# A change to a kernel

A Trainium2 kernel in raw Bass. Each change is traced through the code before it is run; then its result is given, and at the end why.

## The inputs

From the reference program:

~~~python
D_MODEL = 1024
BATCH = 1
SEQ = 256
DEPTH = 1
PLE_DIM = 256
HEAD_DIM = 64
A_Q_HEADS = 8
A_KV_HEADS = 2
A_GROUP = A_Q_HEADS // A_KV_HEADS
A_WINDOW = 128
B_HEADS = 8
B_PATTERNS = ((128, 1), (512, 4), (2048, 16))
N_HEADS_TOTAL = A_Q_HEADS + B_HEADS
A_Q = A_Q_HEADS * HEAD_DIM
A_KV = A_KV_HEADS * HEAD_DIM
B_W = B_HEADS * HEAD_DIM
D_IN = A_Q + 2 * A_KV + 3 * B_W
D_MIX = A_Q + B_W
D_FF = 2816
NUM_BUCKETS = 32
MAX_DISTANCE = 2048
BLOCK = 128
EPS = 1e-6
NEG_INF = -1e30
DEPTH_2 = 2
CTX_LEN = 256
GRID_W = 64
N_HEADS = 8
N_KV_HEADS = 2
KV_GROUP = N_HEADS // N_KV_HEADS
HEAD_DIM_2 = 128
ATTN_WIDTH = N_HEADS * HEAD_DIM_2
KV_WIDTH = N_KV_HEADS * HEAD_DIM_2
ROPE_AXIS_DIM = HEAD_DIM_2 // 2
ROPE_THETA = 10000.0
Q_BLOCK = 128
HYENA_WIDTH = D_MODEL // 2
HYENA_PROJ = 3 * HYENA_WIDTH
SHORT_CONV = 3
FILTER_EMB = 33
FILTER_BANDS = (FILTER_EMB - 1) // 2
FILTER_HIDDEN = 64
FILTER_OUT_GAIN = 0.05
DECAY_TARGET = 1e-2
FAST_DECAY_PCT = 0.3
SLOW_DECAY_PCT = 1.5
def setup_inputs(seed=0):
    out = dict(first_inputs(seed))
    for name, value in second_inputs(seed + 1).items():
        if name != "x":
            out[name + "_2"] = value
    return out
def setup_inputs(seed=0):
    import zlib
    import numpy as np
    out = dict(_drawn_inputs(seed))
    spreads = {}
    factors = {'sinks': 8.0,
     'ffn2_post_g': 3.675,
     'ple_pre_g': 4.846,
     'ctx_2': 3.844,
     'b_mod_2': 4.042,
     'q_norm_2': 8.0,
     'k_norm_2': 8.0,
     'conv_b_2': 8.0,
     'filt_freq_2': 3.848}
    for name, (base, spread) in spreads.items():
        noise = np.random.default_rng([zlib.crc32(name.encode()), seed]).standard_normal(out[name].shape)
        drawn = base * np.exp(spread * noise) if base else spread * noise
        out[name] = jnp.asarray(drawn.astype(out[name].dtype))
    for name, factor in factors.items():
        out[name] = (out[name] * factor).astype(out[name].dtype)
    return out
~~~

## The kernel

This version passes the check below. Parts that the changes do not touch are left out, as marked.

~~~python
from contextlib import ExitStack
import numpy as np
import concourse.bass as bass
from concourse import mybir
F32 = mybir.dt.float32
F32R = mybir.dt.float32r
ALU = mybir.AluOpType
ACT = mybir.ActivationFunctionType
AX = mybir.AxisListType
P = 128
D = 1024
KT = D // P
# ... lines 13 to 96 left out
    at, used = {}, []
# ... lines 98 to 104 left out
PAR_AT, PAR_USED = param_rows()
# ... lines 106 to 117 left out
def lin(i, step, const):
    return const if i is None else i * step + const
# ... lines 120 to 133 left out
def two_blocks_kernel(nc, d):
    with ExitStack() as ctx:
        sems = {}
        def S(name):
            if name not in sems:
                sems[name] = ctx.enter_context(nc.semaphore(name))
            return sems[name]
        K = 1024
        slab = 207 * K + 768
        nc.alloc_sbuf_tensor("slab", [P, slab // 4], F32)
        base = nc.sbuf_base - slab
        def at(name, shape, off, dt=F32):
            assert off + 4 * int(np.prod(shape[1:])) <= slab, name
            return nc.alloc_sbuf_tensor_at(name, shape, dt, offset=base + off)
        X = at("X", [P, KT, TB], 0)
        RAW = at("RAW", [P, RING, CH], 16 * K)
        WHI = at("WHI", [P, RING, CH], 40 * K, F32R)
        WLO = at("WLO", [P, RING, CH], 64 * K, F32R)
        AHI1, ALO1 = at("AHI1", [P, KT, TX], 88 * K, F32R), at("ALO1", [P, KT, TX], 104 * K, F32R)
        AHI2, ALO2 = at("AHI2", [P, KT, TB], 88 * K, F32R), at("ALO2", [P, KT, TB], 104 * K, F32R)
        BIAS = [at("BIAS0", [P, 8, TX], 96 * K), at("BIAS1", [P, 8, TX], 112 * K)]
        SHI1, SLO1 = at("SHI1", [P, RING, 2, TX], 120 * K, F32R), at("SLO1", [P, RING, 2, TX], 132 * K, F32R)
        SHI2, SLO2 = at("SHI2", [P, RING, 2, TB], 120 * K, F32R), at("SLO2", [P, RING, 2, TB], 132 * K, F32R)
        REL, ONEHOT = at("REL", [NBKT, 16], 126 * K), at("ONEHOT", [NBKT, 384], 127 * K)
        MASK, EXT = at("MASK", [16, 384], 138 * K), at("EXT", [16, 384], 140 * K)
        PHI, PLO = at("PHI", [P, 2, TX], 130 * K, F32R), at("PLO", [P, 2, TX], 142 * K, F32R)
        DFT = at("DFT", [P, 2, 2, TB], 120 * K)
        IDFT = at("IDFT", [P, CTILES, TX], 128 * K)
        KR = at("KR", [P, 2, 2, TX], 132 * K)
        KIZ = at("KIZ", [P, 2, 2, TX], 136 * K)
        KRX = at("KRX", [P, 2, TX], 140 * K)
        ROT = at("ROT", [P, P], 142 * K)
        HHI, HLO = at("HHI", [P, HT, TB], 120 * K, F32R), at("HLO", [P, HT, TB], 132 * K, F32R)
        A = 144 * K
        XS, CS, PST = at("XS", [P, 2, D], A), at("CS", [P, 2, D], A + 8 * K), at("PST", [P, 2, TX], A + 16 * K)
        GS = at("GS", [P, 4, P], A + 18 * K)
        HB1, HB2 = at("HB1", [P, FT, TX], A), at("HB2", [P, FT, TB], A)
        MRAW, MLO = at("MRAW", [P, RING, CH // 2], A + 24 * K), at("MLO", [P, RING, CH // 2], A + 24 * K, F32R)
        MHI = at("MHI", [P, RING, CH // 2], A + 36 * K, F32R)
        MROW = at("MROW", [4, 2 * P], 129 * K)
        SQ1, SQ2 = at("SQ1", [P, KT, TX], A), at("SQ2", [P, KT, TB], A)
        FB, TU = at("FB", [P, KT, TX], A + 8 * K), at("TU", [P, KT, TX], A + 16 * K)
        PG = at("PG", [P, KT, TX], A + 16 * K)
        Z = at("Z", [P, 18, TX], A)
        VT1 = at("VT1", [P, 10, P], A + 18 * K)
        KS = at("KS", [P, TX], A + 23 * K)
        SB1 = [at(f"SB1{i}", [P, 4, TX], A + (24 + 6 * i) * K) for i in range(2)]
        SB0 = [at(f"SB0{i}", [P, 4, P], A + (28 + 6 * i) * K) for i in range(2)]
        PT1 = [at(f"PT1{i}", [P, 4, 3 * P], A + (36 + 6 * i) * K) for i in range(2)]
        QKV = at("QKV", [P, 12, TB], A)
        VT2 = at("VT2", [P, 8, P], A + 24 * K)
        HSQ = at("HSQ", [P, 2, TB], 192 * K)
        PB = at("PB", [P, 2, 2, TB], A + 32 * K)
        PT2 = at("PT2", [P, 2, 4, TX], A + 40 * K)
        BR = at("BR", [P, 2, TX], 196 * K)
        ROPE = at("ROPE", [P, 2, TX], 198 * K)
        FW4, DEC = at("FW4", [FH, 2 * HW], A + 36 * K), at("DEC", [P, 2, HW], A + 32 * K)
        HF = at("HF", [P, 2, 2, HW], A + 40 * K)
        ZF = at("ZF", [FE, TX], 192 * K)
        FW = [at(f"FW{i}", [FE if i == 0 else FH, FH], 193 * K + 256 * i) for i in range(3)]
        FU = at("FU", [FH, 4, TX], A + 24 * K)
        HA = at("HA", [FH, 3, TX], A + 28 * K)
        HY = at("HY", [P, 12, TB], A + 24 * K)
        YS = at("YS", [P, 2, CTILES, TX], A + 32 * K)
        VTT = at("VTT", [P, 2, HW], 124 * K)
        A2HI, A2LO = at("A2HI", [P, KT, TB], A + 16 * K, F32R), at("A2LO", [P, KT, TB], A + 32 * K, F32R)
        MG = at("MG", [P, KT, TB], A)
        YF, OUTS = at("YF", [P, KT, TX], A + 16 * K), at("OUTS", [P, 2, D], A + 24 * K)
        GU = at("GU", [P, RING, 2, TX], 192 * K)
        SIL = at("SIL", [P, RING, TB], 192 * K)
        SG = at("SG", [P, 2, 2, TB], 192 * K)
        YT1, YT2 = at("YT1", [P, 2, 2, TX], 192 * K), at("YT2", [P, 2, 2, TX], 196 * K)
        P32 = at("P32", [P, 2, TX], 198 * K)
# ... lines 207 to 212 stand in the diff
            small[0] += (4 * int(np.prod(shape[1:])) + 31) // 32 * 32
            return t
        MOD = sm("MOD", [P, 2, 48, 2])
        GM = sm("GM", [P, 2, 2, 8, 2])
        HG = sm("HG", [P, 2, 8])
        SC = sm("SC", [P, 8, 2])
        SCR = at("SCR", [P, 8, 4], small[0], F32R)
        small[0] += 128
        MSUM = sm("MSUM", [P, 48, 4])
        STD, RC = sm("STD", [P, 40]), sm("RC", [P, 40])
        NM, SMX, RS = sm("NM", [P, 2, 8]), sm("SMX", [P, 2, 8]), sm("RS", [P, 2, 8])
        SINK, SE = sm("SINK", [P, 2, 8]), sm("SE", [P, 2, 8])
        EPSC = sm("EPSC", [P, 2])
        PS = ctx.enter_context(nc.psum_tensor("PS", [P, 8, 512], F32))
        bias_rows = nc.dram_tensor("bias_rows", (16, 384), F32).ap()
        def par(name, first=0, n=1):
            g, row, rows = PAR_AT[name]
            return PAR[:, g, row + first:row + first + n]
        def over_tokens(ap, n):
            return ap.unsqueeze(2).broadcast_to([P, ap.shape[1], n])
        def over_tiles(ap, n):
            return ap.unsqueeze(1).broadcast_to([P, n, ap.shape[1]])
        def ring1(j):
            return PS[:, 4 + j % 3, :].rearrange("p (t n) -> p t n", t=2)
        def projected(b):
            return PS[:, (5, 6, 7, 4)[b], :].rearrange("p (t n) -> p t n", t=2)
        def ringp(j):
            return PS[:, j % 3, :].rearrange("p (t n) -> p t n", t=2)
        def ring2(j, n):
            s = 2 * (j % 3)
            return PS[:, s:s + 2, :] if n == TB else PS[:, s, :].rearrange("p (t n) -> p t n", t=2)
        def acc(m, n):
            return PS[:, m, :] if n == TB else PS[:, m // 2, m % 2 * TX:m % 2 * TX + TX]
        def stat_row(n_norm, t):
            return PS[:, STAT_BANK[n_norm], 0:P * t]
        def load_rows(eng, name):
            g, row, rows = PAR_AT[name]
            src = d[name]
            dims = " ".join("abc"[:len(src.shape)])
            flat = src.rearrange(f"{dims} -> ({dims})") if len(src.shape) > 1 else src
            width = FH if g == 3 else P
            eng.dma_start(GS[row:row + rows, g, 0:width], flat.rearrange("(r n) -> r n", n=width)).then_inc(S(f"in_par{g}"), 16)
        block = ctx.enter_context(nc.Block())
        @block.sync
        def _(sp):
            def load(i, c, src, dst, half=lambda ap, t: ap[:, t * (ap.shape[1] // 2):(t + 1) * (ap.shape[1] // 2), :]):
                if c >= RING:
                    sp.wait_ge(S("lo_done"), lin(i, 3, c - RING + 1))
                for t in range(2):
                    sp.dma_start(half(dst(RAW[:, c % RING, :]), t), half(src, t)).then_inc(S(f"raw{c % RING}"), 16)
            def cols(w, n_first, k=KT, width=2 * P):
                return w.rearrange("(k p) n -> p k n", p=P)[:, :, bass.ds(n_first, width)]
            def by_k(k):
                return lambda r: r.rearrange("p (k n) -> p k n", k=k)
            def mod_load(layer, i, half):
                if half < 0:
                    return
                t = 2 * MODC * layer + half
                if t >= RING:
                    if half == 0:
                        sp.wait_ge(S("act_lo"), 3 * KT)
                    sp.wait_ge(S("mod_used"), lin(i, 6, t - RING + 1))
                k = 4 * (half % 2)
                src = cols(d["w_mod_2"][layer], lin(i, 3 * 2 * P, half // 2 * 2 * P))[:, k:k + 4, :]
                sp.dma_start(MRAW[:, t % RING, :].rearrange("p (k n) -> p k n", k=4), src)\
                  .then_inc(S(f"mod_raw{t % RING}"), 16)
            def gate_up(stage, w, layer=None):
                view = w.rearrange("(k p) (t n) -> p k t n", p=P, t=2)
                def body(i, j, c):
                    if c == 1:
# ... lines 283 to 285 left out
                    if layer == 0 and i is None and j == 1:
                        sp.dma_start(PST[:, :, :], d["p"][0, 0].rearrange("(t p) n -> p t n", p=P)).then_inc(S("in_p"), 16)
                        sp.dma_start(CS[:, :, :], d["ctx_2"][0].rearrange("(t p) n -> p t n", p=P)).then_inc(S("in_ctx"), 16)
                    if layer is not None:
# ... lines 290 to 292 left out
            def down(stage, w, layer=None):
                view = w.rearrange("(k p) n -> p k n", p=P)
                def body(i, j, c):
                    load(i, c, view[:, bass.ds(lin(i, 6, 2 * j), 2), :], by_k(2))
                    if layer is not None and i is None and j < 3:
# ... lines 298 to 315 left out
            sp.dma_start(IDENT[:, :], d["ident"]).then_inc(S("in_ident"), 16)
# ... lines 317 to 353 left out
        def _(pool):
# ... lines 355 to 400 left out
            for layer in range(2):
                ctx_over_rms(2 * layer)
                pool.wait_ge(S(f"tables{layer}"), 160)
                for r, j in enumerate((8, 0, 2, 4, 6)):
                    pool.wait_ge(S("h_rot"), 5 * layer + r + 1)
                    pool.tensor_tensor(QKV[:, j:j + 2, 0:TX], QKV[:, j:j + 2, 0:TX], over_tiles(ROPE[:, 0, :], 2), ALU.mult)\
# ... lines 407 to 410 left out
        def _(act):
# ... lines 412 to 440 left out
            def down(stage, inst, hb, shi, n):
                def body(i, j, c):
                    mods = inst < 2 and i is None
# ... lines 444 to 448 left out
                    if i is not None or j + AHEAD < FT // 2:
# ... lines 450 to 468 left out
            def silus1(stage, inst, pre):
                if inst == 0:
                    mod_hi(0, None, 0)
                def body(i, j, c):
                    if i is None and j == FT - 1:
# ... lines 474 to 482 left out
                    if i is None and j == 0:
# ... lines 484 to 487 left out
                    if inst == 0 and i is None and j == 0:
# ... lines 489 to 507 left out
            for inst, (pre, post) in enumerate(((0, 1), (4, 5))):
# ... lines 509 to 517 left out
                def project(i, j, c):
                    split_w(i, c + AHEAD)
                    if i is None and j == 0:
# ... lines 521 to 598 left out
            for layer in range(2):
# ... lines 600 to 721 left out
                def silus2(i, j, c):
                    if i is None and j == FT - 1:
# ... lines 724 to 737 left out
        def _(dve):
# ... lines 739 to 758 left out
            def down(stage, inst, hb, shi, slo, n):
                def body(i, j, c):
                    mods = inst < 2 and i is None and j < MODC - FT
# ... lines 762 to 764 left out
                    if i is not None or j + AHEAD < FT // 2:
# ... lines 766 to 788 left out
            dve.memset(ONES[:, :], 1.0).then_inc(S("const"), 1)
# ... lines 790 to 820 left out
            for inst, (pre, post) in enumerate(((0, 1), (4, 5))):
                f = f"ffn{inst + 1}"
                def hidden1(i, j, c):
                    if i is None and j == FT - 1:
                        first_hidden(inst, HB1, SHI1, SLO1, TX)
                    if i is None and j == 0:
# ... lines 827 to 833 left out
                    if i is None and j == 0:
                        norm_row(pre, 2)
                    dve.wait_ge(S("pe_done"), lin(i, 3, c + 1))
                    dve.tensor_tensor(GU[:, j % RING, :, :], ring1(j), over_tiles(RT[:, 0:TX], 2), ALU.mult)\
# ... lines 838 to 842 left out
                    if inst == 0 and i is None:
# ... lines 844 to 864 left out
                def z_tiles(i, j, c):
                    split_w(i, c + AHEAD)
                    if i is None and j == 0:
                        norm_row(2, 2)
                    dve.wait_ge(S("pe_done"), lin(i, 3, c + 1))
                    dve.tensor_tensor(GU[:, j % RING, :, :], ring1(j), over_tiles(RT[:, 0:TX], 2), ALU.mult)\
                       .then_inc(S("zt"), 1)
                    dve.wait_ge(S("zt"), lin(i, 6, 2 * j + 1))
                    g, row, _ = PAR_AT["b_in"]
# ... lines 874 to 888 left out
                def score_maxima(g):
# ... lines 890 to 901 left out
                    sinks = over_tiles(SINK[:, 1, 4 * g:4 * g + 4], 2)
# ... lines 903 to 955 left out
            for j in range(4):
# ... lines 957 to 964 left out
                dve.tensor_tensor(GU[:, j % RING, :, :], ringp(j), over_tiles(RT[:, 0:TX], 2), ALU.mult).then_inc(S("pg"), 1)
# ... lines 966 to 1002 left out
            for layer in range(2):
# ... lines 1004 to 1044 left out
                def rotated(r, tile):
# ... lines 1046 to 1048 left out
                    dve.tensor_tensor(BR[:, :, :], PS[:, 7, :].rearrange("p (t n) -> p t n", t=2), over_tiles(ROPE[:, 1, :], 2),
# ... lines 1050 to 1210 left out
                def hidden2(i, j, c):
                    if i is None and j == FT - 1:
# ... lines 1213 to 1231 left out
        def _(pe):
            def product(out, whi, wlo, xhi, xlo, first, last, shared=False):
                pe.matmul(out, whi, xhi, start=first, stop=False, skip_group_check=shared)
                pe.matmul(out, whi, xlo, start=False, stop=False, skip_group_check=shared)
                return pe.matmul(out, wlo, xhi, start=False, stop=last, skip_group_check=shared)
            def weights(c, t, k, width):
                a = k * width + t * P
                return WHI[:, c % RING, a:a + P], WLO[:, c % RING, a:a + P]
            def chunk_ready(i, c):
                pe.wait_ge(S("lo_done"), lin(i, 3, c + 1))
            def by_columns(i, c, outs, hi, lo, n, k_tiles=KT, width=2 * P, ready=None, turn=None):
                chunk_ready(i, c)
                for t, out in enumerate(outs):
                    if turn and t:
                        mod_row_ready(*turn)
                    for k in range(k_tiles):
                        if turn and t and k == 1:
                            mod_turn()
                        if ready and t == 0:
                            ready(k)
                        last = product(out, *weights(c, t, k, width), hi[:, k, 0:n], lo[:, k, 0:n], k == 0, k == k_tiles - 1)
                last.then_inc(S("pe_done"), 1)
            def by_halves(c, outs, hi, lo, x_lo, ctx_lo):
                chunk_ready(None, c)
                for half, (sem, before) in enumerate((x_lo, ctx_lo)):
                    g = slice(TX * half, TX * half + TX)
                    for t, out in enumerate(outs):
                        for k in range(KT):
                            if t == 0:
                                pe.wait_ge(S(sem), before + k + 1)
                            last = product(out[:, g], *weights(c, t, k, 2 * P), hi[:, k, g], lo[:, k, g],
                                           half == 0 and k == 0, k == KT - 1, shared=True)
                last.then_inc(S("pe_done"), 1)
            def down(stage, inst, shi, slo, n):
                def body(i, j, c):
                    chunk_ready(i, c)
                    pe.wait_ge(S("hs_lo"), lin(i, 3, FT // 2 * inst + j + 1))
                    end = i is None and j == FT // 2 - 1
                    for m in range(KT):
                        if m == KT // 2 and inst < 2 and i is None and j <= MODC - FT:
                            mod_row_ready(inst, None, FT + j - 1)
                            mod_turn()
                        for kk in range(2):
                            start = i is None and j == 0 and kk == 0 and (n == TB or m % 2 == 0)
                            last = product(acc(m, n), *weights(c, m, kk, D), shi[:, j % RING, kk, 0:n],
                                           slo[:, j % RING, kk, 0:n], start, end and kk == 1, shared=True)
                    last.then_inc(S("pe_done"), 1)
                    if stage in ("ffn1_dn", "ffn2_dn") and i is None and j < MODC - FT:
                        modulation(inst, None, FT + j)
                steps(pe, stage, body, tail=2)
            def mod_row_ready(layer, i, g):
                pe.wait_ge(S("mod_row"), lin(i, 3, MODC * layer + g + 1))
            def mod_turn():
                for t in range(2):
                    last = pe.transpose(PS[:, 7, 4 * t:4 * t + 4], MROW[:, t * P:t * P + P], IDENT[0:4, 0:4])
                last.then_inc(S("mod_tr"), 1)
            def modulation(layer, i, g):
                if g:
                    pe.wait_ge(S("mod_col"), lin(i, 3, MODC * layer + g))
                for hh in range(2):
                    t = 2 * (MODC * layer + g) + hh
                    pe.wait_ge(S("mod_lo"), lin(i, 6, t + 1))
                    for kk in range(4):
                        k = 4 * hh + kk
                        for w in (MHI, MLO):
                            last = pe.matmul(PS[0:4, 7, TX:TB], SCR[:, k, :], w[:, t % RING, kk * 2 * P:kk * 2 * P + 2 * P],
                                             start=k == 0 and w is MHI, stop=k == KT - 1 and w is MLO)
                    last.then_inc(S("mod_used"), 1)
            def norm_sums(n_norm, t, src):
                for k in range(KT):
                    pe.wait_ge(S("n_sq"), KT * n_norm + k + 1)
                    last = pe.matmul(stat_row(n_norm, t), ONES[:, :], src[:, k, 0:P * t], start=k == 0, stop=k == KT - 1)
                last.then_inc(S("n_ss"), 1)
# ... lines 1305 to 1310 stand in the diff
            pe.wait_ge(S("in_x"), 16)
            for b in range(4):
                for k in (2 * b, 2 * b + 1):
                    for t in range(2):
                        last = pe.transpose(PS[:, b, k % 2 * TX + t * P:k % 2 * TX + t * P + P], XS[:, t, k * P:k * P + P], IDENT[:, :])
                last.then_inc(S("tr_x"), 1)
            for n, g in enumerate((0, 2)):
                rows = PAR_USED[g]
                pe.wait_ge(S(f"in_par{g}"), 16 * sum(at[0] == g for at in PAR_AT.values()))
                pe.transpose(PS[:, 4 + n, 0:rows], GS[0:rows, g, :], IDENT[0:rows, 0:rows]).then_inc(S("tr_par"), 1)
            pe.wait_ge(S("const"), 3)
            def later_parameters():
                for n, g in enumerate((1, 3)):
                    rows = PAR_USED[g]
                    pe.wait_ge(S(f"in_par{g}"), 16 * sum(at[0] == g for at in PAR_AT.values()))
                    last = pe.transpose(PS[:, 1, n * P:n * P + rows], GS[0:rows, g, :], IDENT[0:rows, 0:rows])
                last.then_inc(S("tr_par"), 1)
                pe.wait_ge(S("in_p"), 16)
                for k in range(2):
                    for t in range(2):
                        last = pe.transpose(PS[:, 2, k * TX + t * P:k * TX + t * P + P], PST[:, t, k * P:k * P + P], IDENT[:, :])
                last.then_inc(S("tr_p"), 1)
                pe.wait_ge(S("in_bias"), 48)
                pe.matmul(PS[0:16, 3, 0:384], REL[:, :], ONEHOT[:, :], start=True, stop=True).then_inc(S("mm_ext"), 1)
            def context():
                pe.wait_ge(S("in_ctx"), 16)
                pe.wait_ge(S("n_std"), 1)
                pe.wait_ge(S("par_ev"), 4)
                pe.wait_ge(S("p_ev"), 1)
                pe.wait_ge(S("ext_ev"), 1)
                for b in range(4):
                    for k in (2 * b, 2 * b + 1):
                        for t in range(2):
                            last = pe.transpose(PS[:, b, k % 2 * TX + t * P:k % 2 * TX + t * P + P], CS[:, t, k * P:k * P + P],
                                                IDENT[:, :])
                    last.then_inc(S("tr_c"), 1)
            for inst, (pre, post) in enumerate(((0, 1), (4, 5))):
                f = f"ffn{inst + 1}"
                def gate_up(i, j, c):
                    first = i is None and j == 0
                    if first and inst == 0:
                        pe.wait_ge(S("par_ev"), 2)
                        pe.wait_ge(S("x_ev"), 4)
                    if j >= RING:
                        pe.wait_ge(S("gu"), lin(i, 3, FT * inst + j - RING + 1))
                    out = ring1(j)
                    by_columns(i, c, [out[:, 0, :], out[:, 1, :]], AHI1, ALO1, TX,
                               ready=wait_k("act_lo", 3 * KT * inst) if first else None,
                               turn=(inst, i, j - 1) if j else None)
# ... lines 1360 to 1366 stand in the diff
                            later_parameters()
                        elif j == 1:
                            context()
                steps(pe, f + "_gu", gate_up)
                if inst == 0:
                    pe.wait_ge(S("c_ev"), 4)
                down(f + "_dn", inst, SHI1, SLO1, TX)
# ... lines 1374 to 1386 stand in the diff
                    if g:
                        pe.wait_ge(S("a_sb"), 3 * g)
                    else:
                        pe.wait_ge(S("zt"), 18)
                    for hl in (0, 2, 1, 3):
                        h = 4 * g + hl
                        p0 = 64 * (h % 2)
                        if hl == 1:
                            pe.wait_ge(S("a_even"), g + 1)
                        if h < 8:
                            q = Z[p0:p0 + 64, h // 2, :]
                            k = Z[p0:p0 + 64, 4, :] if h // 4 == h % 2 else KS[p0:p0 + 64, :]
                        else:
                            q, k = Z[p0:p0 + 64, 6 + (h - 8) // 2, :], Z[p0:p0 + 64, 10 + (h - 8) // 2, :]
                        pe.matmul(PS[:, hl % 2, hl // 2 * TX:hl // 2 * TX + TX], q[:, P:TX], k[:, :], start=True, stop=True)
                        last = pe.matmul(PS[:, 2, hl * P:hl * P + P], q[:, 0:P], k[:, 0:P], start=True, stop=True)
                        if hl == 2:
                            last.then_inc(S("a_even"), 1)
                    last.then_inc(S("a_s"), 1)
                def keys_first(g):
                    s = g % 2
                    pe.wait_ge(S("a_p"), g + 1)
                    pe.wait_ge(S("a_p0"), g + 1)
                    if g:
                        pe.wait_ge(S("a_pt"), g)
                    else:
                        pe.wait_ge(S("vt_ev"), 3)
                    for hl in range(4):
                        for src, col in ((SB0[s][:, hl, :], 0), (SB1[s][:, hl, 0:P], P), (SB1[s][:, hl, P:TX], 2 * P)):
                            last = pe.transpose(PS[:, 3 + hl, col:col + P], src, IDENT[:, :])
                    last.then_inc(S("a_tr"), 1)
                def mixed(g):
                    s = g % 2
                    pe.wait_ge(S("a_pt"), g + 1)
                    if g:
                        pe.wait_ge(S("act_lo"), 2 * KT + 2 * g)
                    for hl in range(4):
                        h = 4 * g + hl
                        p0 = 64 * (h % 2)
                        v, c0 = (0, 64 * g) if h < 8 else (2 + 2 * ((h - 8) // 2), p0)
                        out = PS[p0:p0 + 64, 7, hl // 2 * TX:hl // 2 * TX + TX]
                        pe.matmul(out, VT1[:, v, c0:c0 + 64], PT1[s][:, hl, 0:TX], start=True, stop=False)
                        last = pe.matmul(out[:, P:TX], VT1[:, v + 1, c0:c0 + 64], PT1[s][:, hl, TX:3 * P], start=False, stop=True)
                    last.then_inc(S("a_pv"), 1)
                pe.wait_ge(S("ks"), 32)
                scores(0)
                for b in range(3):
                    for a in range(4 * b, min(4 * b + 4, 10)):
                        tile = 5 if a < 2 else 13 + a // 2
                        last = pe.transpose(PS[:, 3 + b, a % 4 * P:a % 4 * P + P], Z[:, tile, a % 2 * P:a % 2 * P + P], IDENT[:, :])
                    last.then_inc(S("vt_tr"), 1)
                for g in range(4):
                    if g < 3:
                        scores(g + 1)
                    if g:
                        mixed(g - 1)
                    keys_first(g)
                mixed(3)
                for j in range(4):
                    if j >= RING:
                        pe.wait_ge(S("f_ev"), j - RING + 1)
                    out = ring1(j)
# ... lines 1449 to 1454 stand in the diff
            c = FIRST["ple_proj"]
            chunk_ready(None, c)
            for m in range(KT):
                if m == 6:
                    pe.wait_ge(S("n_std"), 6)
                for k in range(2):
                    last = product(projected(m // 2)[:, m % 2, :], *weights(c, m, k, D), PHI[:, k, :], PLO[:, k, :], k == 0, k == 1)
            last.then_inc(S("pe_done"), 1)
            for j in range(4):
                if j < RING:
                    pe.wait_ge(S("xt"), 2 * KT + 2 * j + 2)
                else:
                    pe.wait_ge(S("pg"), j - RING + 1)
# ... lines 1468 to 1476 stand in the diff
                    if l == 0:
                        pe.wait_ge(S(f"tables{layer}"), 160)
                    else:
                        pe.wait_ge(S("f_h"), 3 * layer + l)
                    pe.matmul(PS[0:FH, 7, 0:TX], FW[l][:, :], ZF[:, :] if l == 0 else HA[:, l - 1, :], start=True, stop=True)\
                      .then_inc(S("f_mm"), 1)
                def taps(t):
                    if t == 0:
                        pe.wait_ge(S("f_h"), 3 * layer + 3)
                        pe.wait_ge(S("n_std"), 9 + 2 * layer)
                    else:
                        pe.wait_ge(S("f_dec"), 4 * layer + 2)
                    for r in range(2):
                        last = pe.matmul(PS[:, 6 + r, :], HA[:, 2, t * P:t * P + P], FW4[:, r * HW:r * HW + HW],
                                         start=True, stop=True)
                    last.then_inc(S("f_taps"), 1)
                def spectrum(half):
                    if half == 0:
                        pe.wait_ge(S("f_dec"), 4 * layer + 4)
                    else:
                        pe.wait_ge(S("f_kc"), 5 * layer + 3)
                    for ct in (2 * half, 2 * half + 1):
                        for r in range(2):
                            for t in range(2):
                                last = pe.matmul(PS[:, 6 + ct % 2, :], DFT[:, r, t, ct * P:ct * P + P], HF[:, t, r, :],
# ... lines 1502 to 1507 stand in the diff
                    n = TB if layer == 0 or q >= 4 else TX
                    if q >= RING:
                        pe.wait_ge(S("qkv_ev"), 6 * layer + q - RING + 1)
                    out = ring2(q, n)
                    outs = [out[:, 0, :], out[:, 1, :]]
                    if q == 0 and layer == 0:
                        by_halves(FIRST[f"qkv{layer}"], outs, AHI2, ALO2, ("act_lo", 5 * KT), ("ctx_lo", 0))
                    else:
                        if q == 4 and layer == 1:
                            pe.wait_ge(S("ctx_lo"), 3 * KT)
                        by_columns(None, FIRST[f"qkv{layer}"] + q, outs, AHI2, ALO2, n,
                                   ready=wait_k("act_lo", KT * (5 + 2 * layer)) if q == 0 else None)
                    beside[q]()
                tq = nt // P
                def key_sums():
                    pe.wait_ge(S("h_sq"), 5 * layer + 1)
                    pe.wait_ge(S("f_fix"), 2 * layer + 2)
                    for kv in range(2):
                        last = pe.matmul(PS[:, 6 + kv, :], ONES[:, :], HSQ[:, kv, :], start=True, stop=True)
                    last.then_inc(S("h_ss"), 1)
                def query_sums(pair):
                    pe.wait_ge(S("h_sq"), 5 * layer + pair + 2)
                    for h in (2 * pair, 2 * pair + 1):
                        for t in range(tq):
                            last = pe.matmul(PS[:, 6, h * tq + t:h * tq + t + 1], HSQ[:, h % 2, t * P:t * P + P], ONES[:, 0:1],
                                             start=True, stop=True)
                    last.then_inc(S("h_ss"), 1)
                def rotate(r, tile):
                    if r == 0:
                        pe.wait_ge(S("h_kn"), 2 * layer + 2)
                    else:
                        pe.wait_ge(S("h_gain"), 4 * layer + r)
                        pe.wait_ge(S("h_sin"), 5 * layer + r)
                    for j in range(2):
                        last = pe.matmul(PS[:, 7, j * TX:j * TX + TX], ROT[:, :], QKV[:, tile + j, 0:TX], start=True, stop=True)
                    last.then_inc(S("h_rot"), 1)
                for q in range(6):
                    if q < RING:
                        pe.wait_ge(S("qkv_ev"), 6 * layer + q + RING + 1)
                    else:
                        pe.wait_ge(S("hy_taps"), 24 * layer + 4 * (q - RING + 1))
                    out = ring2(q, nt)
                    by_columns(None, FIRST[f"hy{layer}"] + q, [out[:, 0, :], out[:, 1, :]], AHI2, ALO2, nt)
                    if q == 0:
                        spectrum(1)
                    elif q == 1:
                        key_sums()
                    elif q >= 3:
                        rotate(q - 3, (8, 0, 2)[q - 3])
                        query_sums(q - 3)
                rotate(3, 4)
                query_sums(3)
                rotate(4, 6)
                groups = nt // TX
                def turned(grp):
                    pe.wait_ge(S("hy_v"), HT * (layer + 1))
                    pe.wait_ge(S("hy_taps"), 24 * (layer + 1))
                    if grp:
                        pe.wait_ge(S("y_vt"), 2 * layer + grp)
                    for t in range(2):
                        for m in range(HT):
                            last = pe.transpose(PS[:, t, m * P:m * P + P], HY[:, 8 + m, TX * grp + t * P:TX * grp + t * P + P],
                                                IDENT[:, :])
                    last.then_inc(S("y_tr"), 1)
                def forward(y):
                    h = y % 2
                    y += 4 * layer
                    pe.wait_ge(S("y_vt"), y // 2 + 1)
                    if y >= 2:
                        pe.wait_ge(S("y_mul"), 7 * (y - 1))
# ... lines 1578 to 1598 left out
                    inverse(0)
                    forward(2)
                    inverse(1)
                    forward(3)
                last_y = 2 * groups - 1
                units = [(0, h) for h in range(NH2)] + ([(1, h) for h in range(NH2)] if layer == 0 else [])
                u0 = 2 * NH2 * layer
                def scores2(u):
                    grp, h = units[u]
                    if u >= 2:
                        pe.wait_ge(S("b_ex"), 2 * (u0 + u - 1))
                    for t in range(2):
                        q = QKV[:, h, TX * grp + t * P:TX * grp + t * P + P]
                        if grp == 0:
                            last = pe.matmul(PS[:, 2 * (u % 2) + t, :], q, QKV[:, 8 + h // 4, :], start=True, stop=True)
                        else:
                            last = pe.matmul(PS[:, 2 * (u % 2), TX * t:TX * t + TX], q, QKV[:, 8 + h // 4, TX:TB], start=True, stop=True)
                    last.then_inc(S("b_s"), 1)
                def values(u):
                    grp, h = units[u]
                    pe.wait_ge(S("b_pt"), u0 + u + 1)
                    if u >= 2:
                        pe.wait_ge(S("b_o"), u0 + u - 1)
                    kts = range(4) if grp == 0 else range(2, 4)
                    for a, kt in enumerate(kts):
                        last = pe.matmul(PS[:, 6 + u % 2, 0:TX], VT2[:, 2 * kt + h // 4, :], PT2[:, u % 2, a, :],
                                         start=a == 0, stop=a == len(kts) - 1)
                    last.then_inc(S("b_pv"), 1)
                pe.wait_ge(S("h_sum"), 5 * (layer + 1))
                scores2(0)
                inverse(last_y - 1)
                inverse(last_y)
                for a in range(8):
                    last = pe.transpose(PS[:, 4 + a // 4, a % 4 * P:a % 4 * P + P], QKV[:, 10 + a % 2, a // 2 * P:a // 2 * P + P],
                                        IDENT[:, :])
                last.then_inc(S("v_tr"), 1)
                for u, (grp, h) in enumerate(units):
                    if u + 1 < len(units):
                        scores2(u + 1)
                    if u:
                        values(u - 1)
                    if u == 0:
                        pe.wait_ge(S("v_ev"), layer + 1)
                    pe.wait_ge(S("b_p"), 2 * (u0 + u) + 2)
                    for a in range(4 if grp == 0 else 2):
                        for t in range(2):
                            last = pe.transpose(PS[:, 4 + a // 2, a % 2 * TX + t * P:a % 2 * TX + t * P + P],
                                                PB[:, u % 2, t, a * P:a * P + P], IDENT[:, :])
                    last.then_inc(S("b_tr"), 1)
                values(len(units) - 1)
                for j in range(2):
                    if j == 0:
                        pe.wait_ge(S("b_o"), u0 + len(units))
                    outs = [PS[:, 4 * j + t, 0:nt] for t in range(4)]
                    by_columns(None, FIRST[f"oh{layer}"] + j, outs, HHI, HLO, nt, k_tiles=HT, width=4 * P,
                               ready=wait_k("hh_lo", HT * layer) if j == 0 else None)
                def mix(i, m):
                    c = FIRST[f"mix{layer}"] + 3 * m
                    for g, (hi, lo) in enumerate(((AHI2, ALO2), (AHI2, ALO2), (A2HI, A2LO))):
                        if m == 0:
                            if g == 0:
                                pe.wait_ge(S("oh_ev"), 2 * (layer + 1))
                            if g == 2:
                                pe.wait_ge(S("a2_lo"), KT * (layer + 1))
                        elif g < 2:
                            pe.wait_ge(S("gate"), lin(i, 2, 8 * layer + 2 * (m - 1) + g + 1))
                        else:
                            pe.wait_ge(S("merge"), lin(i, 3, 12 * layer + 3 * (m - 1) + 2))
                        out = ring2(g, nt)
                        by_columns(i, c + g, [out[:, 0, :], out[:, 1, :]], hi, lo, nt)
# ... lines 1669 to 1674 stand in the diff
                        pe.wait_ge(S("xo"), 2 * KT * layer + 2 * (nt // TX))
                    out = ring2(j, nt)
# ... lines 1677 to 1682 stand in the diff
                        pe.wait_ge(S("h"), lin(i, 3, FT * inst + j - RING + 1))
                    out = ring2(j, nt)
                    outs = [out[:, 0, :], out[:, 1, :]]
                    if i is None and j == 0 and layer == 0:
                        by_halves(c, outs, AHI2, ALO2, ("act_lo", 6 * KT), ("ctx_lo", KT))
                    else:
                        by_columns(i, c, outs, AHI2, ALO2, nt,
                                   ready=wait_k("act_lo", KT * (6 + 2 * layer)) if i is None and j == 0 else None)
                steps(pe, f"gu{layer}", gate_up2)
                pe.wait_ge(S("h"), FT * (inst + 1))
                down(f"dn{layer}", inst, SHI2, SLO2, nt)
            pe.wait_ge(S("xd"), 3 * KT)
            norm_sums(12, 2, SQ1)
            for t in range(2):
                for a in range(2):
                    for k in range(4 * a, 4 * a + 4):
                        pe.wait_ge(S("yf"), k + 1)
                        last = pe.transpose(PS[:, 2 * t + a, k % 4 * P:k % 4 * P + P], YF[:, k, t * P:t * P + P], IDENT[:, :])
                    last.then_inc(S("out_tr"), 1)
_NAMES = ["x", "p", "rel_bias", "ffn1_pre_g", "ffn1_w_gu", "ffn1_w_down", "ffn1_post_g", "attn_pre_g", "w_in", "b_in",
          "sinks", "w_out", "b_out", "attn_post_g", "ffn2_pre_g", "ffn2_w_gu", "ffn2_w_down", "ffn2_post_g",
          "ple_pre_g", "w_ple_gate", "w_ple_proj", "ple_post_g", "c_2", "ctx_2", "c_ctx_2", "w_mod_2", "b_mod_2",
          "norm_mix_2", "w_in_2", "q_norm_2", "k_norm_2", "conv_w_2", "conv_b_2", "filt_w1_2", "filt_b1_2",
          "filt_w2_2", "filt_b2_2", "filt_w3_2", "filt_b3_2", "filt_w4_2", "filt_freq_2", "hyena_bias_2",
          "w_o_attn_2", "w_o_hyena_2", "w_out_2", "norm_ffn_2", "w_gate_up_2", "w_down_2", "norm_final_2"]
def kernel(**inputs):
    import concourse.bacc as bacc
    from concourse.bass_utils import run_bass_kernel_spmd
    nc = bacc.Bacc("TRN2", target_bir_lowering=False, num_devices=1)
    tensors = {n: np.ascontiguousarray(inputs[n]) for n in _NAMES}
    tensors.update(shape_tables())
    arrays, aps = {}, {}
    for name, a in tensors.items():
        arrays[f"in_{name}_dram"] = a
        aps[name] = nc.dram_tensor(f"in_{name}_dram", a.shape, mybir.dt.from_np(a.dtype), kind="ExternalInput").ap()
    aps["out"] = nc.dram_tensor("out_0_dram", (1, TX, D), F32, kind="ExternalOutput").ap()
    two_blocks_kernel(nc, aps)
    r = run_bass_kernel_spmd(nc, [arrays], core_ids=[0])
    return r.results[0]["out_0_dram"]
~~~

## The check

Each version is built for the chip and then run in the instruction-level simulator with its race detector on. The run must end, and the outputs must be finite and agree with the reference within bounds. A version can fail by a data race, a semaphore race, a deadlock, NaN or inf, wrong values, a read of memory that it has not written, or a refusal by the build. The simulator fills memory that was never written with NaN and refuses most reads of bytes that still belong to an earlier tile. The race detector takes semaphore waits and drains, with what follows from them, as order. Queue order serves between TensorE's matmuls and transposes, except in the row-tile case below; on another engine it does not order a compute instruction's write after an earlier compute instruction's read, whatever the distance. It also counts as data races, when nothing orders them, two engines on one PSUM bank and 32-partition quadrant, reads included; two matmuls from different row tiles of one tiling mode into one bank and quadrant; and two Pool instructions in which different Q7 cores both read or both write the same 16 partitions, the cores being counted from each operand's start partition. A wait on an engine's compute instruction covers its earlier compute instructions. Most reads of SBUF or PSUM bytes last written under another tensor's name are refused, padding included.

## Change 1, to the kernel above

~~~diff
--- before.py
+++ after.py
@@ -207,6 +207,7 @@
         RT = at("RT", [P, TB], 200 * K)
         PAR = at("PAR", [P, 4, P], 202 * K)
         IDENT, ONES = at("IDENT", [P, P], 204 * K), at("ONES", [P, P], 204 * K + 512)
+        STEADY = at("STEADY", [P, 2 * P], 204 * K)
         small = [205 * K]
         def sm(name, shape):
             t = at(name, shape, small[0])
@@ -1305,6 +1306,9 @@
             def norm_sum_added(count, n_norm):
                 pe.wait_ge(S("n_pre"), 3 * count + 3)
                 pe.matmul(stat_row(n_norm, 2), ONES[:, :], SQ1[:, 0, :], start=True, stop=True).then_inc(S("n_ss"), 1)
+            def keep_clock(bank, n):
+                for _ in range(n):
+                    pe.matmul(PS[:, bank, 0:2 * P], ONES[:, :], STEADY[:, :], start=True, stop=True)
             def wait_k(sem, before):
                 return lambda k: pe.wait_ge(S(sem), before + k + 1)
             pe.wait_ge(S("in_ident"), 16)
@@ -1360,7 +1364,7 @@
                     if i is None and j == 0 and inst == 0:
                         pe.wait_ge(S("sc_lo"), 1)
                     modulation(inst, i, j)
-                    if i is None and j == 0:
+                    if i is None and j == (0, 1)[inst]:
                         norm_sum_added(2 * inst, pre)
                     if inst == 0 and i is None:
                         if j == 0:
@@ -1374,13 +1378,14 @@
                 norm_sums(post, 2, SQ1)
                 if inst == 1:
                     break
+                keep_clock(7, 9)
                 def project(i, j, c):
                     if j >= RING:
                         pe.wait_ge(S("zt"), lin(i, 6, 2 * (j - RING) + 1))
                     out = ring1(j)
                     by_columns(i, c, [out[:, 0, :], out[:, 1, :]], AHI1, ALO1, TX,
                                ready=wait_k("act_lo", KT) if i is None and j == 0 else None)
-                    if i is None and j == 0:
+                    if i is None and j == 1:
                         norm_sum_added(1, 2)
                 steps(pe, "b1_in", project)
                 def scores(g):
@@ -1449,6 +1454,7 @@
                     by_columns(None, FIRST["b1_out"] + j, [out[:, 0, :], out[:, 1, :]], AHI1, ALO1, TX,
                                ready=wait_k("act_lo", 2 * KT) if j == 0 else None)
                 norm_sums(3, 2, SQ1)
+                keep_clock(7, 11)
             pe.wait_ge(S("p_lo"), 1)
             pe.wait_ge(S("gu"), 2 * FT)
             pe.wait_ge(S("mod_col"), 2 * MODC)
@@ -1468,9 +1474,10 @@
                 out = ringp(j)
                 by_columns(None, FIRST["ple_gate"] + j, [out[:, 0, :], out[:, 1, :]], AHI1, ALO1, TX,
                            ready=wait_k("act_lo", 4 * KT) if j == 0 else None)
-                if j == 0:
+                if j == 1:
                     norm_sum_added(3, 6)
             norm_sums(7, 2, SQ1)
+            keep_clock(7, 9)
             for layer in range(2):
                 nt = TB if layer == 0 else TX
                 def network(l):
@@ -1502,6 +1509,7 @@
                                                  start=r + t == 0, stop=r + t == 2)
                     last.then_inc(S("f_k"), 1)
                 norm_sums(8 + 2 * layer, 4, SQ2)
+                keep_clock(7, 9)
                 beside = [lambda: network(0), lambda: network(1), lambda: network(2), lambda: taps(0), lambda: taps(1),
                           lambda: spectrum(0)]
                 for q in range(6):
@@ -1669,6 +1677,7 @@
                 mix(None, 0)
                 with pe.Fori(0, 3) as i:
                     mix(i, 1)
+                keep_clock(7, (9, 5)[layer])
                 pe.wait_ge(S("merge"), 12 * (layer + 1))
                 for j in range(4):
                     if j >= RING:
@@ -1677,6 +1686,7 @@
                     by_columns(None, FIRST[f"out{layer}"] + j, [out[:, 0, :], out[:, 1, :]], AHI2, ALO2, nt,
                                ready=wait_k("mg_lo", KT * layer) if j == 0 else None)
                 norm_sums(9 + 2 * layer, nt // P, SQ2)
+                keep_clock(7, 9)
                 inst = 2 + layer
                 def gate_up2(i, j, c):
                     if j >= RING:
~~~

### Trace

1. The hunks in order.
 - `STEADY = at("STEADY", [P, 2 * P], 204 * K)`: a new F32 SBUF name over offset 204K, beside `IDENT` and `ONES`.
 - `keep_clock(bank, n)`: n TensorE matmuls into `PS[:, bank, 0:256]`, stationary `ONES`, moving `STEADY`, with no waits or increments.
 - `gate_up`: `norm_sum_added(2 * inst, pre)` stays at j = 0 for inst 0 and moves to j = 1 for inst 1.
 - `keep_clock(7, 9)` after the ffn1 post-norm sums; `project` moves `norm_sum_added(1, 2)` to j = 1.
 - `keep_clock(7, 11)` after `norm_sums(3, 2, SQ1)`.
 - `ple_gate`: `norm_sum_added(3, 6)` moves to j = 1; `keep_clock(7, 9)` after `norm_sums(7, 2, SQ1)`.
 - In each layer: `keep_clock(7, 9)` after the first norm sums, `keep_clock(7, (9, 5)[layer])` after the mix loop, and `keep_clock(7, 9)` after the out-projection sums.

2. The bytes of `STEADY`. Shape [128, 256] in F32 is 1024 bytes per partition, from 204K to 205K. `IDENT` is [128, 128] at 204K, covering 204K to 204K+512. `ONES` is [128, 128] at 204K+512, covering the rest up to 205K. `small = [205 * K]` begins exactly where `STEADY` ends. The assertion in `at` compares 205K with a slab of 207K+768, so the allocation itself succeeds. No new space is consumed; the new name is purely an alias of two existing tensors.

3. Operand legality of the new matmul. The output is 256 fp32 columns, 1 KiB of one 2 KiB bank, within the one-bank limit that the Trainium skill's PSUM page gives. Stationary is 128 by 128, moving is 128 by 256, both F32 and both starting at partition 0. `norm_sums` already uses F32 `ONES` against F32 data with the same form. Start and stop are both set, so no open group is needed. The build has no printed reason to refuse it.

4. Who writes `STEADY` before its first read? The printed writers of these bytes are `sp.dma_start(IDENT[:, :], d["ident"]).then_inc(S("in_ident"), 16)` and `dve.memset(ONES[:, :], 1.0).then_inc(S("const"), 1)`. The first writes under the name `IDENT`, the second under `ONES`. `STEADY` is created by the diff, and every added line has been listed in step 1: its only use is as `STEADY[:, :]` in the moving position of `keep_clock`. Lines left out belong to the version before the change, where the name did not exist, so none can write it. Hence the bytes hold finite data, but each was last written under another tensor's name.

5. Does something legitimise that read? Order is fine: PE has waited on `in_ident` at 16 and `const` at 3 well before. However, the check states that most reads of bytes last written under another tensor's name are refused, padding included. Other overlaid names, such as `AHI1` and `AHI2`, are a different matter: they are distinct tensors whose phases write their own data first. For `STEADY` there is no such phase. The read of columns 0 to 127 meets `IDENT` bytes and columns 128 to 255 meet `ONES` bytes, all 1024 bytes under foreign names. The first `pe.matmul` in `keep_clock(7, 9)` for inst 0 is unconditional and is therefore refused.

6. Can anything altered stop the run before that call? The call is reached after ffn1's `gate_up`, `down` and `norm_sums(post, 2, SQ1)`. For inst 0, `(0, 1)[inst]` is 0, so `norm_sum_added(0, 0)` remains at j = 0 exactly as before. No other altered line executes on PE ahead of the first `keep_clock`. No engine other than PE is altered at all, so no earlier deadlock or wrong value is introduced.

7. Bank 7 at that first call. Its previous users are the `modulation` rows and the `mod_turn` transposes. With MODC = 6·1024/256 = 24 and FT = 2816/128 = 22, `down` issues modulation for g = 22 and 23 at j = 0 and 1, and turns at j = 0, 1 and 2. FT // 2 = 11, so eight more steps follow, each waiting on `hs_lo`, and then `norm_sums` waits on `n_sq`. PE has no printed wait for `mod_col` at 24 here. Whether the evacuating engine's last read of the turned columns is covered depends on lines left out of the ACT and DVE sections. If `STAT_BANK[1]` were 7, a pending reader would also be a concern; that constant is left out. A race here is possible but not shown.

8. `project`, the moved sum at j = 1. DVE's `z_tiles` at j = 0 calls `split_w(i, c + AHEAD)` and then `norm_row(2, 2)`, which needs the sum. PE at j = 1 needs `lo_done` for chunk 1. If the chunks up to AHEAD are split beforehand, with AHEAD at least 1, chunk 1 is ready while DVE stands in `norm_row`. `AHEAD` and the prologue are not printed, so this remains conditional. There is no ring wait while j < RING.

9. `gate_up` for inst 1 at j = 1. Before the moved sum, PE takes `turn=(1, None, 0)`, which waits on `mod_row` at 25, and `modulation(1, None, 1)`, which waits on `mod_col` at 25. DVE meanwhile reaches `norm_row(pre, 2)` at j = 0 before its first `gu`. If DVE produced either semaphore after that point, a cycle would close; the producing lines are left out. This lies later than step 5 anyway. The remaining `keep_clock` calls repeat the same foreign read, so each carries the same refusal whatever their bank state.

10. Weighing. The certain fault is the read of `STEADY`, which nobody writes under that name; it is met on every schedule at the first added matmul, after ffn1's post-norm sums. The bank 7 ordering and the moved sums are only possible faults and rest on lines left out; the cycle for inst 1 would come later. The forecast is a refused read of another tensor's bytes.

Verdict before the run: it reads memory that it has not written, or goes out of bounds (chance of passing: 4 in 100).

### Result

The version read memory that it had not written, or went out of bounds.

~~~text
RuntimeError: Attempt to read data for sbuf tensor STEADY_135 (id: 93) accessed memory that's potentially conflicting with
  - IDENT_133 (line 147, 
~~~

## Trying a fix

Steps 4 and 5 of the trace found this fault. The message sets the read of `STEADY_135` against `IDENT_133`, the name under which the DMA filled the first half; it is cut after `line 147`. A repair must put writers and reader under one name. `small` leaves 96 bytes free, too few for separate storage.

~~~diff
--- before.py
+++ after.py
@@ -207,6 +207,6 @@
         RT = at("RT", [P, TB], 200 * K)
         PAR = at("PAR", [P, 4, P], 202 * K)
-        IDENT, ONES = at("IDENT", [P, P], 204 * K), at("ONES", [P, P], 204 * K + 512)
         STEADY = at("STEADY", [P, 2 * P], 204 * K)
+        IDENT, ONES = STEADY[:, 0:P], STEADY[:, P:2 * P]
         small = [205 * K]
         def sm(name, shape):
~~~

The identity DMA and the `ONES` memset now write the two halves of `STEADY` itself, and every `keep_clock` read follows the waits on `in_ident` and `const`. Addresses and the space total stay the same. Slicing a slice is already done with `out[:, 0, :]`. What remains is what the refusal hid: a reader of bank 7 not yet covered at the first call, a statistics bank equal to 7, or a cycle from the sum moved to j = 1. Left-out lines decide these. Chance of passing: 72 in 100.

The patched version deadlocked.

~~~text
DeadlockException: Deadlock detected!
simulate(): machine quiescent with 57 timeline(s) still parked — deadlock:
  core 0 I-1269: parked on SemWait { wait: SyncWait { sync_type: semaphore, id: 133, ant_name: Some("xt"), wait_mode: sem_ge_imm, wait_value: Some(17), wait_reg: None }, receive_overhead_ns: 35 }
  core 0 I-1271: parked on DeviceAcquire { device: Engine { engine: Pool, component: WAIT_STAGE }, role: OTHER, parts: DeviceParts { mask: 65535, mode: 0 } }
  core 0 I-1273: parked on DeviceAcquire { device: Engine { engine: Pool, component: WAIT_STAGE }, role: OTHER, parts: DeviceParts { mask: 65535, mode: 0 } }
  core 0 I-1275: parked on DeviceAcquire { device: Engine { engine: Pool, component: WAIT_STAGE }, role: OTHER, parts: DeviceParts { mask: 65535, mode: 0 } }
[cut]
~~~

### A second try, on top of the first

The run shows that the refused read is gone and that a deadlock it hid now shows, likely the one weighed in step 9. The cut message has Pool parked on `xt` at 17. With KT = 8, PE's `ple_gate` waits start at 18, so 17 belongs to the third update of x, the one after ffn2; likely the first two finished. In ffn2, DVE enters `norm_row(pre, 2)` at j = 0, before its first `gu`, and needs `norm_sum_added(2, 4)`. The change puts that sum at j = 1, behind `mod_row` at 25 and `mod_col` at 25. Likely one of these is raised after `norm_row`, closing a cycle. The sum must precede both waits, so for ffn2 it returns to j = 0; the other two moved sums have no modulation in front of them.

~~~diff
--- before.py
+++ after.py
@@ -1365,5 +1365,5 @@
                         pe.wait_ge(S("sc_lo"), 1)
                     modulation(inst, i, j)
-                    if i is None and j == (0, 1)[inst]:
+                    if i is None and j == 0:
                         norm_sum_added(2 * inst, pre)
                     if inst == 0 and i is None:
~~~

At j = 0 PE again issues the ffn2 sum before any wait on `mod_row` or `mod_col` at 25, the order of the passing version, so `norm_row` can finish and the cycle opens. No count or space changes. The moved sums in `project` and `ple_gate` remain; `project` likely already ran. Still open are the later `keep_clock` calls on bank 7, should a statistics row or an uncovered reader share that bank, and the sum in `ple_gate`. Chance of passing: 76 in 100.

The patched version passed the check.

The run confirms, in the simulator and not on a chip, that both patches together pass. The first only quiets the check: the addresses and values stay the same. The second cures the deadlock and gives up one of three moved sums. "The sum must precede both waits" goes beyond the printed lines: one late producer suffices, and the producers of `mod_row`, of `mod_col` and of `mod_lo`, on which `modulation` also waits, are left out, so the try guessed there.

## Why change 1 failed

The first fault is decided by the check's own rule: most reads of bytes last written under another tensor's name are refused. Before the change, `IDENT` and `ONES` were each written and read under their own names, and no second name was used to read them.

The second fault is a cycle of waits. An engine that raises a semaphore only after it has received a sum cannot serve a wait that stands in front of that sum. In ffn2 the change put `turn=(inst, i, j - 1)` and `modulation(inst, i, j)` of j = 1 ahead of `norm_sum_added(2 * inst, pre)`, while `norm_row(pre, 2)` still asks for it at j = 0. Before the change the sum was issued at j = 0, ahead of the waits of j = 1. That the single line cleared the deadlock bears out the order; which of the awaited semaphores closes the cycle rests on left-out lines.

On a chip (not run) the aliased read would return finite, finished data: PE has waited for `in_ident` at 16 and `const` at 3. The passing version writes the same bank 7 columns from the same places. On the code, only the checker objects to this read.

The trace in hindsight. The forecast was right for the first result, and steps 4 and 5 decided it. Behind it stood a second fault, which step 9 had described as a condition.

Steps 7, 8 and 9 rested on left-out lines and said so. The patched version keeps `keep_clock(7, 9)` and the `project` sum at j = 1, so for the check neither the bank 7 doubt of step 7 nor the cycle of step 8 is a fault. Step 9 named two waits in front of the moved sum; `modulation` also waits there on `mod_lo` at 51 and 52, and `chunk_ready` on `lo_done`. The cycle that step 9 feared is now borne out: with the read mended and the ffn2 sum at j = 1 the run deadlocked, and with that sum back at j = 0 it passed. Step 10 ranked it as only possible, which was all that the printed lines allowed.

To carry over. When a change adds a second tensor name over bytes already in use, check for each read that the last write of its bytes was made under the name being read; finished and finite bytes under the old names do not satisfy this check. When it moves an instruction that another engine waits for, list the waits that now stand in front of it, and ask whether any of them is raised only after that engine has got past its own wait, by that engine or by another that depends on it.
